# A change to a kernel

A Trainium2 kernel in raw Bass. Each change is traced through the code before it is run; then its result is given, and at the end why.

## The inputs

From the reference program:

~~~python
D_MODEL = 1024
BATCH = 1
SEQ = 512
DEPTH = 4
N_MIXERS = 3
D_FF = 4 * D_MODEL
Q_BLOCK = 128
ROPE_BASE = 10000.0
EPS = 1e-6
NEG_INF = -1e30
MLA_HEADS = 8
MLA_Q_RANK = 256
MLA_KV_RANK = 128
MLA_NOPE = 128
MLA_ROPE = 64
MLA_V = 128
SB_HEADS = 16
SB_HEAD_DIM = D_MODEL // SB_HEADS
RET_HEADS = 4
RET_KEY_DIM = D_MODEL // RET_HEADS
RET_VAL_DIM = 2 * D_MODEL // RET_HEADS
RET_CHUNK = 128
N_MLA_LAYERS = (DEPTH + 2) // 3
N_SB_LAYERS = (DEPTH + 1) // 3
N_RET_LAYERS = DEPTH // 3
DEPTH_2 = 1
HEAD_DIM = 64
ROPE_DIMS = HEAD_DIM // 4
ROPE_THETA = 500000.0
NORM_EPS = 1e-6
NEG_INF_2 = -1e30
NSA_HEADS = 8
NSA_KV_GROUPS = 2
NSA_Q_PER_KV = NSA_HEADS // NSA_KV_GROUPS
CMP_BLOCK = 32
CMP_STRIDE = 16
CMP_HIDDEN = 256
SLC_BLOCK = 64
SLC_TOPN = 16
FORCE_SCORE = 1e3
WIN = 512
NSA_QBLOCK = 64
DIL_PATTERNS = ((128, 1), (512, 4), (2048, 16))
DIL_GROUPS = len(DIL_PATTERNS)
DIL_HEADS_PER_GROUP = 4
DIL_WIDTH = DIL_HEADS_PER_GROUP * HEAD_DIM
DIL_BLOCK = 128
def setup_inputs(seed=0):
    out = dict(first_inputs(seed))
    for name, value in second_inputs(seed + 1).items():
        if name != "x":
            out[name + "_2"] = value
    return out
def setup_inputs(seed=0):
    import zlib
    import numpy as np
    out = dict(_drawn_inputs(seed))
    spreads = {}
    factors = {'mla_q_norm': 4.087,
     'ret_gn_g': 2.841,
     'norm1_g_2': 5.163,
     'nsa_q_norm_2': 8.0,
     'nsa_k_norm_2': 8.0,
     'cmp_pe_k_2': 8.0,
     'cmp_pe_v_2': 7.553,
     'dil_q_norm_2': 8.0,
     'dil_k_norm_2': 8.0,
     'norm2_g_2': 13.544}
    for name, (base, spread) in spreads.items():
        noise = np.random.default_rng([zlib.crc32(name.encode()), seed]).standard_normal(out[name].shape)
        drawn = base * np.exp(spread * noise) if base else spread * noise
        out[name] = __import__('jax').numpy.asarray(drawn.astype(out[name].dtype))
    for name, factor in factors.items():
        out[name] = (out[name] * factor).astype(out[name].dtype)
    return out
~~~

## The kernel

This version passes the check below. Parts that the changes do not touch are left out, as marked.

~~~python
from collections import Counter, namedtuple
from contextlib import ExitStack
import numpy as np
import concourse.bass as bass
from concourse import mybir
T = 512
D = 1024
P = 128
C = D // P
TB = T // P
FF = 4 * D
LAYERS = 4
# ... lines 13 to 16 left out
AHEAD = 2
LIN_BANKS = 4
MLA_H, MLA_NOPE, MLA_ROPE, MLA_V = 8, 128, 64, 128
SB_H, SB_D = 16, 64
RET_H = 4
NSA_H, NSA_G, HD = 8, 2, 64
# ... lines 23 to 28 left out
BLOCK = 16
SPARSE = 128
# ... lines 31 to 39 left out
ADA_COLS = 1536
ADA_GROUPS = 6 * D // ADA_COLS
ADA_FIRST = 2 * D
# ... lines 43 to 49 left out
UNITS = 18
STATS = 2 * UNITS
ARENA = 52
# ... lines 53 to 64 left out
MAT_WIDTHS = {"ident": P, "rot_mla": P, "rot_nsa": P, "window": P}
PHASE_WIDTHS = {
    "mla": {"causal": T},
    "sb": {"strict": P, "fill_future": P, "suffix": P, "minus_ones": P},
# ... lines 69 to 72 left out
PHASE_OFFSET = {"mla": 2 * T, "ret": 2 * T, "peer": 2 * T}
# ... lines 74 to 80 left out
def head_tiles(what):
    order = head_order()
    return sum(2 if kind == "s" else 1 for kind, _ in order[:order.index(what) + 1])
def due(step, steps, count):
    return range(step * count // steps, (step + 1) * count // steps)
# ... lines 86 to 91 stand in the diff
    f32, f16, i32, u32 = mybir.dt.float32, mybir.dt.float16, mybir.dt.int32, mybir.dt.uint32
    ACT, ALU, AX = mybir.ActivationFunctionType, mybir.AluOpType, mybir.AxisListType
    n_slots = sum(slots_of(s) for s in stages)
    ctx = ExitStack()
    with ctx:
        def sb(name, shape, dt=f32):
            return ctx.enter_context(nc.sbuf_tensor(name, shape, dt))
        def sem(name):
            return ctx.enter_context(nc.semaphore(name))
        x = sb("x", [P, C, T])
        h = sb("h", [P, C, T])
        rows = sb("rows", [P, ARENA + C + 2 + 7, T])
        arena = rows[:, 0:ARENA, :]
        y = rows[:, ARENA:ARENA + C, :]
        rinv = rows[:, ARENA + C, :]
        tmp = rows[:, ARENA + C + 1, :]
        pc = rows[:, ARENA + C + 2:ARENA + C + 9, :].rearrange("p c t -> p (c t)")
        ring = sb("ring", [P, RING, SLOT])
        halves = sb("halves", [P, RING, 2, SLOT], f16)
        lasting = sb("lasting", [P, T + P + VEC_COLS])
# ... lines 112 to 114 left out
        scalars = sb("scalars", [P, 192])
# ... lines 116 to 119 left out
        same = sb("same", [P, 8 * E2_PART], f16)
# ... lines 121 to 126 left out
        ps = ctx.enter_context(nc.psum_tensor("ps", [P, 8, T], f32))
        ident, rot_mla, rot_nsa, window = (mat[:, i, :] for i in range(4))
# ... lines 129 to 134 left out
        arena16 = arena[:, :, :].bitcast(f16).rearrange("p c (a t) -> p c a t", a=2)
# ... lines 136 to 144 left out
        def const(kind, name):
            at = PHASE_OFFSET.get(kind, 0)
            for k, w in PHASE_WIDTHS[kind].items():
                if k == name:
                    return pc[:, at:at + w]
                at += w
            raise KeyError(name)
# ... lines 152 to 156 left out
        s_phase = sem("phase_loaded")
# ... lines 158 to 190 left out
        s_ac = sem("scalar_chain")
# ... lines 192 to 207 left out
        s_pt = sem("probs_transposed")
        s_ptc = sem("probs_copied")
        s_pv = sem("mixed_values")
        s_o = sem("head_out")
        s_oh = sem("head_out_high")
# ... lines 213 to 218 stand in the diff
        s_dec = sem("decayed")
        s_gated = sem("gated")
        s_merge = sem("merged")
        s_gains = sem("head_gains")
        s_stat = sem("head_squares")
# ... lines 224 to 256 left out
        def mla_rows():
            rows = []
            for hd in range(MLA_H):
                half = slice(64 * (hd % 2), 64 * (hd % 2) + 64)
# ... lines 261 to 271 left out
        def nsa_pairs():
            pairs = []
            for j in range(4):
                for qb in range(TB):
                    q = slice(qb * P, qb * P + P)
                    n = (qb + 1) * P
                    for br in range(3):
                        pair = []
                        for g in range(NSA_G):
                            hd = 4 * g + j
                            half = slice(64 * g, 64 * g + 64)
# ... lines 283 to 292 left out
                            pair.append(Row([seg], gates[:, qb, 3 * hd + br:3 * hd + br + 1], ok, j, qb,
                                            br == 0, br == 2, arena16[:, j] if qb == TB - 1 and br == 2 else None,
                                            64 * g, 64))
                        pairs.append(pair)
            return pairs
        def dil_pairs():
            pairs = []
            for c in range(2):
                for qb in range(TB):
                    q = slice(qb * P, qb * P + P)
                    n = (qb + 1) * P
                    pair = []
                    for odd in range(2):
                        half = slice(64 * odd, 64 * odd + 64)
                        segs = []
                        for g in range(DIL_G):
                            at = 256 + 256 * g + 64 * (2 * c + odd)
                            segs.append(Seg([(arena[half, 8 + 4 * g + c, q], arena[half, 10 + 4 * g + c, 0:n])], n,
                                            const("nsa", f"dil{g}")[:, (TB - 1 - qb) * P:T],
                                            [(P, nat(kb)[:, at:at + 64]) for kb in range(qb + 1)]))
                        pair.append(Row(segs, None, None, 4 + c, qb, True, True,
                                        arena16[:, 8 + c] if qb == TB - 1 else None, 64 * odd, 64))
                    pairs.append(pair)
            return pairs
        cmp_k = arena[:, 48, 0:32]
        cmp_v = arena[:, 48, 64:192]
# ... lines 319 to 324 stand in the diff
        unit_rows = list(range(6)) + list(range(8, 20))
        unit_gains = [v("nsa_q")] * 4 + [v("nsa_k", 1), v("nsa_k", 2)]
        for g in range(DIL_G):
            unit_gains += [v("dil_q", g)] * 2 + [v("dil_k", g)] * 2
        part_rows = E2_PART * DENSE // T
        acts = rows[:, 0:2 * part_rows, :].rearrange("p c t -> p (c t)").rearrange("p (e t) -> p e t", t=DENSE)
        acts16 = acts.bitcast(f16).rearrange("p e (b a t) -> p e a b t", a=2, t=BLOCK)
# ... lines 332 to 342 left out
        digits16 = half2[:, 24 * T:25 * T].bitcast(f16).rearrange("p (a n o) -> p a n o", a=2, o=2)
        keys16 = half2[:, 25 * T:25 * T + picked].bitcast(f16).rearrange("p (g c k) -> p g c k", c=2, k=PEER_K)
        iota16_h = half2[:, 16 * T + TB * CANDS:16 * T + TB * CANDS + PEER_K // 2].bitcast(f16)
        match = half2[:, 4 * T:8 * T].bitcast(f16).rearrange("p (n a) -> p n a", a=PEER_K)
# ... lines 347 to 378 left out
        def _(sp):
# ... lines 380 to 383 left out
            def stream(lo, hi, freed=s_used):
                whole = (hi - lo) // RING if lo >= RING else 0
                if whole > 1:
                    with sp.Fori(0, whole) as i:
                        for j in range(RING):
                            sp.wait_ge(freed, i * RING + (lo + j - RING + 1))
                            sp.dma_start(ring[:, (lo + j) % RING, :], wstream[i * RING + (lo + j)])\
                                .then_inc(s_slot[(lo + j) % RING], 16)
# ... lines 392 to 394 left out
            def stream_with_ada(lo, base):
                with sp.Fori(0, ADA_GROUPS) as g:
                    for j in range(C):
                        sp.wait_ge(s_used, g * C + (lo + j - RING + 1))
                        sp.dma_start(ring[:, (lo + j) % RING, :], wstream[g * C + (lo + j)])\
                            .then_inc(s_slot[(lo + j) % RING], 16)
# ... lines 401 to 413 left out
            for n, (kind, layer) in enumerate(stages):
                end = at + slots_of((kind, layer))
# ... lines 416 to 419 left out
                elif kind in PHASE_WIDTHS:
# ... lines 421 to 425 left out
                    lo = PHASE_OFFSET.get(kind, 0)
                    wide = sum(PHASE_WIDTHS[kind].values())
                    sp.dma_start(pc[:, lo:lo + wide], phase[kind]).then_inc(s_phase, 16)
                    if kind in ("mla", "ret"):
                        sp.dma_start(pc[:, 6 * T:7 * T].bitcast(i32), positions.to_broadcast([P, T]))\
                            .then_inc(s_phase, 16)
# ... lines 432 to 451 left out
        def _(pool):
            def weights_low(j, loops=0):
                pool.wait_ge(s_whigh, loops + (j + 1))
                nc.gpsimd.tensor_tensor(halves[:, j % RING, 1, :], ring[:, j % RING, :], halves[:, j % RING, 0, :],
                                        ALU.subtract).then_inc(s_wlow, 1)
# ... lines 457 to 463 left out
            def lows(lo, hi):
                whole = (hi - lo) // RING
                if whole:
                    with pool.Fori(0, whole) as i:
                        for j in range(RING):
                            weights_low(lo + j, i * RING)
                for n in range(lo + whole * RING, hi):
                    weights_low(n)
            done, end, updates = 0, 0, 0
            for n, stage in enumerate(stages):
                if n:
                    lows(done, end + AHEAD)
                squares = y if stage[0] == "peer" else h
                for k in (0, 2):
                    pool.wait_ge(s_xsq, C * n + k + 2)
                    nc.gpsimd.tensor_tensor(squares[:, k, :], squares[:, k, :], squares[:, k + 1, :],
                                            ALU.add).then_inc(s_first_pairs, 1)
# ... lines 481 to 486 stand in the diff
                lows(done, end + AHEAD)
                done = end + AHEAD
                for k in range(POOL_ADDS):
                    pool.wait_ge(s_normed_out, C * updates + k + 1)
# ... lines 491 to 493 left out
            lows(done, first + SPLIT_AHEAD)
# ... lines 495 to 509 left out
            for stretch, count in enumerate(STEPS):
# ... lines 511 to 523 left out
        def _(pe):
# ... lines 525 to 547 left out
            def token_means(squares, place, first, last, done=s_mean):
# ... lines 549 to 551 left out
                if last:
                    mm.then_inc(done, 1)
            def token_norms(place):
                seen["minv"] += 1
                pe.wait_ge(s_minv, seen["minv"])
                for tb in range(TB):
                    mm = nc.tensor.matmul(ps[:, place, tb * P:tb * P + P], mean_inv[:, tb:tb + 1].to_broadcast([P, P]),
                                          ident, start=True, stop=True)
# ... lines 560 to 627 left out
            def row_blocks(rows, places):
# ... lines 629 to 632 left out
                for i in range(len(rows) + lag + 2):
# ... lines 634 to 643 left out
                    if lag <= i < len(rows) + lag:
# ... lines 645 to 647 left out
                        for sg in r.segs:
# ... lines 649 to 651 left out
                            src = probs(places, i - lag)
# ... lines 653 to 658 left out
                    if i >= lag + 2:
                        r = rows[i - lag - 2]
                        gi = group_of.index(r.group)
                        if r.qb == 0 and r.start and gi >= 2:
                            pe.wait_ge(s_o, base_group + gi - 1)
# ... lines 664 to 667 left out
                        todo = [(s, kb, nk, va) for s, sg in enumerate(r.segs) for kb, (nk, va) in enumerate(sg.values)]
# ... lines 669 to 671 left out
                        mm.then_inc(s_pv, 1)
# ... lines 673 to 675 left out
                pe.wait_ge(s_o, seen["group"])
# ... lines 677 to 684 left out
            def first_sums():
# ... lines 686 to 689 left out
                for j in range(2 * C):
                    nc.tensor.matmul(b[:, j:j + 1], ada_sum[:, j * P:j * P + P], ones[:, 0:1], start=(j == 0), stop=False,
                                     skip_group_check=True)
# ... lines 693 to 700 left out
            def mla(layer):
# ... lines 702 to 731 left out
                for tb in range(TB):
                    for half in range(2):
# ... lines 734 to 736 left out
                        mm.then_inc(s_used if tb == TB - 1 and half else s_tile, 1)
# ... lines 738 to 748 left out
                linear([arena16[:, k] for k in range(C)], 8, after=after)
            def ffn(layer, with_ada):
# ... lines 751 to 753 left out
                with pe.Fori(0, FF // P // 8 - 1) as i:
                    for j in range(8):
                        pe.wait_ge(s_evac, i * 8 + (t0 + j - LIN_BANKS + 1))
                        pe.wait_ge(s_wlow, i * 8 + (n0 + j + 1))
                        for k in range(C):
                            mm = split_tile(ps[:, (t0 + j) % LIN_BANKS, :], (n0 + j) % RING,
                                            slice(k * P, k * P + P), h16[:, k], k == 0, k == C - 1)
# ... lines 761 to 767 left out
                    output_norm(m)
                linear([hidden[:, k] for k in range(FF // P)], C, after=after)
            def stick_breaking():
                input_norm(h)
                linear([h16[:, k] for k in range(C)], 16, True)
# ... lines 773 to 819 stand in the diff
                input_norm(h)
                for hd in range(RET_H):
                    linear([h16[:, k] for k in range(C)], 4, hd == 0)
                    linear_tokens(1)
# ... lines 824 to 838 left out
                    for m in range(4):
                        n = seen["rv"]
                        if n >= 2:
                            pe.wait_ge(s_o, seen["group"] - 1)
# ... lines 843 to 847 left out
                        mm.then_inc(s_pv, 1)
# ... lines 849 to 853 left out
            def pair_rows(pairs, places, fill):
# ... lines 855 to 857 left out
                for i in range(n + lag + 1):
# ... lines 859 to 869 left out
                    if lag <= i < n + lag:
                        pair = pairs[i - lag]
                        at = 0
                        for s in range(len(pair[0].segs)):
                            for c, row in enumerate(pair):
# ... lines 875 to 879 left out
                                src = probs(places, 2 * (i - lag) + c)
# ... lines 881 to 887 left out
                    if i >= lag + 1:
                        pair = pairs[i - lag - 1]
                        group = pair[0].group
                        if pair[0].qb == 0 and pair[0].start and group >= 2:
                            pe.wait_ge(s_o, base_group + group - 1 - pairs[0][0].group)
                        seen["ptc"] += 2 * len(pair[0].segs)
                        pe.wait_ge(s_ptc, seen["ptc"])
                        todo = [(s, kb) for s, sg in enumerate(pair[0].segs) for kb in range(len(sg.values))]
# ... lines 896 to 903 left out
                        mm.then_inc(s_pv, 1)
# ... lines 905 to 907 left out
                pe.wait_ge(s_o, seen["group"])
            def nsa():
# ... lines 910 to 919 left out
                def turn(u, src, n):
# ... lines 921 to 929 left out
                    lo = P * (u % UNITS)
# ... lines 931 to 963 left out
                for kind in range(2):
                    for m in range(2):
                        b = bank()
                        for late in range(2):
                            w = slot()
                            src = arena16[:, 44 + 2 * kind + late].rearrange("p a (g c s) -> p a g c s", g=NSA_G, s=8)
# ... lines 970 to 1160 left out
        def _(act):
# ... lines 1162 to 1204 left out
            def mean_roots(place):
                seen["mean"] += 1
                act.wait_ge(s_mean, seen["mean"])
                nc.scalar.activation(mean_root, ps[:, place, 0:TB], ACT.Sqrt, scale=1.0 / D,
                                     bias=epsb[:, 0:1]).then_inc(s_mroot, 1)
# ... lines 1210 to 1213 left out
            def split_input(shift, squares=h, place=IN_NORM[0], first=0, begun=False):
# ... lines 1215 to 1218 left out
                for k in range(C):
                    act.wait_ge(s_scaled, seen["scaled"] + k + 1)
                    if shift is not None:
                        nc.scalar.activation(h16[:, k, 0], y[:, k, :], ACT.Identity,
                                             bias=mod[:, shift + k:shift + k + 1]).then_inc(s_hhigh, 1)
# ... lines 1224 to 1242 left out
            def row_blocks(rows, places):
# ... lines 1244 to 1246 left out
                for i in range(len(rows) + lag + 3):
                    if i < len(rows):
                        r = rows[i]
                        keys = sum(sg.keys for sg in r.segs)
                        buf = probs(places, i)[:, 0:keys]
                        act.wait_ge(s_negmax, base_row + i + 1)
                        nc.scalar.activation(buf, buf, ACT.Exp, scale=q_neg[:, r.qb:r.qb + 1],
                                             bias=row_bias[:, i % 4:i % 4 + 1],
                                             accum_out=small[:, 4 + i % 4:5 + i % 4]).then_inc(s_prob, 1)
                    if lag <= i < len(rows) + lag:
                        r = rows[i - lag]
                        if i - lag >= len(places.turned):
                            act.wait_ge(s_pv, base_pv + i - lag - len(places.turned) + 1)
                        for s, sg in enumerate(r.segs):
# ... lines 1261 to 1264 left out
                            nc.scalar.activation(turned(places, i - lag)[s][0:nk, 0:n], ps[0:nk, 3 + g % 3, 0:n],
                                                 ACT.Copy).then_inc(s_ptc, 1)
                            seen["pt"] += 1
                    if i >= lag + 3 and rows[i - lag - 3].dest is not None:
                        r = rows[i - lag - 3]
                        act.wait_ge(s_pv, base_pv + i - lag - 2)
                        nc.scalar.activation(r.dest[:, 0], ps[r.out_lo:r.out_lo + r.out_n, 6 + gi % 2, :],
                                             ACT.Copy).then_inc(s_oh, 1)
# ... lines 1273 to 1276 left out
            def mla():
# ... lines 1278 to 1289 left out
                nc.scalar.activation(arena[:, 28, :], b, ACT.Copy, scale=1.0 / W_SCALE).then_inc(s_evac, 1)
                for root, place, features in ((kv_root, KV_NORM[0], 128), (q_root, Q_MEANS, 256)):
                    seen["latmean"] += 1
                    act.wait_ge(s_latmean, seen["latmean"])
                    nc.scalar.activation(root, ps[:, place, 0:TB], ACT.Sqrt, scale=1.0 / features,
                                         bias=eps_weighted[:, 0:1]).then_inc(s_latroot, 1)
# ... lines 1296 to 1312 left out
            def ffn(with_ada):
                split_input(3 * C)
                t0, u0, r0, d0 = seen["tile"], seen["used"], seen["relu"], seen["hid"]
                with act.Fori(0, FF // P // 8) as i:
                    for j in range(8):
# ... lines 1318 to 1329 left out
                        nc.scalar.activation(hidden[:, bass.ds(i * 8 + j, 1), 0, :]
                                             .rearrange("p o t -> p (o t)"), relu, ACT.Copy).then_inc(s_hid, 1)
# ... lines 1332 to 1337 left out
                for n in range(FF // P):
                    feed(u0 + n + 1 + AHEAD)
                    if with_ada and n < ADA_PIECES:
# ... lines 1341 to 1343 left out
                        nc.scalar.activation(ada_high[:, n * D:n * D + D], ada_sum[:, n * D:n * D + D], ACT.Copy)\
# ... lines 1345 to 1352 left out
            def stick_breaking():
                split_input(0)
                for m in range(16):
                    weighted(arena[:, m, :], 1, scale=SB_D ** -0.5 if m < 8 else 1.0)
# ... lines 1357 to 1388 stand in the diff
                    use(4)
                t = seen["tile"]
                seen["tile"] += 1
                nc.scalar.activation(dst, ps[:, t % LIN_BANKS, :], ACT.Copy, scale=1.0 / W_SCALE).then_inc(s_evac, 1)
            def retention():
# ... lines 1394 to 1396 left out
                for hd in range(RET_H):
# ... lines 1398 to 1405 left out
                    for m in range(4):
                        seen["pv"] += 1
                        act.wait_ge(s_pv, seen["pv"])
                        b = ps[:, 6 + m % 2, :]
                        square(y[:, 4 + m, :], b)
                        nc.scalar.activation(y[:, m, :], b, ACT.Copy).then_inc(s_o, 1)
# ... lines 1412 to 1414 left out
            def pair_rows(pairs, places, between):
                lag, n = places.lag, len(pairs)
                base_row, base_pv, base_pt = seen["row"], seen["pv"], seen["pt"]
                for i in range(n + lag + 2):
                    between(i)
                    if i < n:
                        for c, row in enumerate(pairs[i]):
                            at = 2 * i + c
                            buf = probs(places, at)[:, 0:sum(sg.keys for sg in row.segs)]
# ... lines 1424 to 1427 left out
                    if lag <= i < n + lag:
                        pair = pairs[i - lag]
                        if 2 * (i - lag) >= len(places.turned):
                            act.wait_ge(s_pv, base_pv + i - lag - len(places.turned) // 2 + 1)
# ... lines 1432 to 1440 left out
                    if i >= lag + 2 and pairs[i - lag - 2][0].dest is not None:
                        row = pairs[i - lag - 2][0]
                        act.wait_ge(s_pv, base_pv + i - lag - 1)
                        nc.scalar.activation(row.dest[:, 0], ps[:, 5 + row.group % 2, :], ACT.Copy).then_inc(s_oh, 1)
                seen["row"] += 2 * n
                seen["pv"] += n
            def nsa():
# ... lines 1448 to 1450 left out
                for m in range(20):
# ... lines 1452 to 1457 left out
                    else:
                        for g in range(NSA_G):
                            for odd in range(2):
                                last = nc.scalar.activation(arena[64 * odd:64 * odd + 64, m, 256 * g:256 * g + 256],
                                                            b[64 * g:64 * g + 64, odd:T:2], ACT.Copy,
                                                            scale=1.0 / W_SCALE)
                        last.then_inc(s_evac, 1)
                def roots(n):
                    seen["stat"] += 1
                    act.wait_ge(s_stat, seen["stat"])
                    nc.scalar.activation(y[0:STATS, 4, 0:n], ps[0:STATS, 6, 0:n], ACT.Sqrt, scale=1.0 / HD,
                                         bias=epsb[0:STATS, 0:1]).then_inc(s_statr, 1)
# ... lines 1470 to 1636 left out
        def _(dve):
            seen = Counter()
            def link(ins):
                seen["vd"] += 1
                ins.then_inc(s_vd, 1)
                dve.wait_ge(s_vd, seen["vd"])
# ... lines 1643 to 1645 left out
            def mul(out_, a, b):
                return nc.vector.tensor_tensor(out_, a, b, ALU.mult)
# ... lines 1648 to 1704 left out
            def head_low(r, gi):
                dve.wait_ge(s_oh, seen["group"] + 1)
                nc.vector.tensor_tensor(r.dest[:, 1], ps[r.out_lo:r.out_lo + r.out_n, 6 + gi % 2, :], r.dest[:, 0],
                                        ALU.subtract).then_inc(s_o, 1)
                seen["group"] += 1
# ... lines 1710 to 1775 left out
            def angles(inv, parts=(0, 1)):
# ... lines 1777 to 1780 left out
                for i in parts:
# ... lines 1782 to 1787 left out
                    for part in TWO_PI:
                        link(nc.vector.scalar_tensor_tensor(out=r, in0=k, scalar=-part, in1=src, op0=ALU.mult,
                                                            op1=ALU.add))
                        src = r
# ... lines 1792 to 1798 left out
            def row_blocks(rows, places, between):
# ... lines 1800 to 1803 left out
                for i in range(len(rows) + lag + 4):
                    if i < len(rows):
# ... lines 1806 to 1810 left out
                        buf = probs(places, i)
# ... lines 1812 to 1828 left out
                    if 1 <= i < len(rows) + 1:
                        r = rows[i - 1]
                        keys = sum(sg.keys for sg in r.segs)
                        buf = probs(places, i - 1)[:, 0:keys]
# ... lines 1833 to 1842 left out
            def mla():
                first = seen["mla"] == 0
                for k, name in enumerate(("q_norm", "q_norm", "kv_norm")):
                    own = latent_gains[k]
                    at = v(name, 2 * seen["mla"] + k) if k < 2 else v(name, seen["mla"])
                    last = nc.vector.tensor_scalar(own, at, 1.0 / W_SCALE, None, ALU.mult)
                    if k == 2:
                        last.then_inc(s_latgain, 1)
                split_input(0, 0, begun=first)
                angles(v("inv_mla"), (0,))
                for k in range(3):
# ... lines 1854 to 1856 left out
                    nc.vector.scalar_tensor_tensor(out=latent16[:, k, 1], in0=ps[:, (seen["tile"] + k) % LIN_BANKS, :],
                                                   scalar=latent_gains[k], in1=latent16[:, k, 0], op0=ALU.mult,
                                                   op1=ALU.subtract).then_inc(s_evac, 1)
# ... lines 1860 to 1892 left out
            def ffn(with_ada):
                split_input(2, 3 * C)
                d0, base = seen["hid"], seen["ada"]
                with dve.Fori(0, FF // P // 8) as i:
                    for j in range(8):
# ... lines 1898 to 1901 left out
                        nc.vector.tensor_tensor(chunk[:, 1, :], (rinv, tmp)[j % 2][:, :], chunk[:, 0, :],
                                                ALU.subtract).then_inc(s_hidl, 1)
# ... lines 1904 to 1909 left out
                if with_ada:
                    for n in range(ADA_PIECES):
# ... lines 1912 to 1914 left out
                        nc.vector.tensor_tensor(ada_low[:, piece], ada_sum[:, piece], ada_high[:, piece],
                                                ALU.subtract).then_inc(s_adal, 1)
# ... lines 1917 to 1931 left out
            def ada_groups(m):
                for g in (2 * m - 2, 2 * m - 1):
                    seen["adag"] += 1
                    dve.wait_ge(s_adag, seen["adag"])
                    own = tmp.rearrange("p (a n) -> p a n", n=P)
                    diagonal = ident.rearrange("p (a n) -> p a n", a=1).to_broadcast([P, TB, P])
                    mul(own, ps[:, 6 + g % 2, :].rearrange("p (a n) -> p a n", n=P), diagonal).then_inc(s_adax, 1)
                    dve.wait_ge(s_adax, seen["adag"])
                    link(nc.vector.tensor_reduce(out=mod[:, TB * g:TB * g + TB], in_=own, axis=AX.X, op=ALU.add))
# ... lines 1941 to 1970 stand in the diff
                split_input(0, 0)
                angles(v("inv_ret"))
                seen["trig"] += 2
                dve.wait_ge(s_trig, seen["trig"])
                cos, sin = pc[:, 0:T], pc[:, T:2 * T]
                for hd in range(RET_H):
                    tiles(4)
                    for a in (16, 18):
                        first, second = arena[:, a, :], arena[:, a + 1, :]
                        mul(y[:, 4, :], first, cos).then_inc(s_vd, 1)
                        mul(y[:, 5, :], second, sin).then_inc(s_vd, 1)
                        mul(y[:, 6, :], second, cos).then_inc(s_vd, 1)
                        seen["vd"] += 3
                        link(mul(y[:, 7, :], first, sin))
                        nc.vector.tensor_tensor(first, y[:, 4, :], y[:, 5, :], ALU.subtract).then_inc(s_rot, 1)
# ... lines 1986 to 1988 left out
                    decay = const("ret", "decay")[:, hd * T:hd * T + T]
                    for kb in range(TB):
# ... lines 1991 to 1993 left out
                        mul(arena[:, 28 + kb, 0:w], ps[:, 4 + kb % 2, 0:w], decay[:, 0:w]).then_inc(s_dec, 1)
# ... lines 1995 to 2002 left out
            def pair_rows(pairs, places):
# ... lines 2004 to 2006 left out
                for i in range(n + lag + 3):
# ... lines 2008 to 2030 left out
                    if i >= lag + 3 and pairs[i - lag - 3][0].dest is not None:
                        row = pairs[i - lag - 3][0]
                        dve.wait_ge(s_oh, seen["group"] + 1)
                        nc.vector.tensor_tensor(row.dest[:, 1], ps[:, 5 + row.group % 2, :], row.dest[:, 0],
                                                ALU.subtract).then_inc(s_o, 1)
                        seen["group"] += 1
                    if 1 <= i < n + 1:
                        for c, row in enumerate(pairs[i - 1]):
                            rw = 2 * (i - 1) + c
                            buf = probs(places, rw)[:, 0:sum(sg.keys for sg in row.segs)]
# ... lines 2041 to 2049 left out
            def nsa():
# ... lines 2051 to 2061 left out
                dve.wait_ge(s_phase, seen["phase"])
# ... lines 2063 to 2076 left out
                def roped(u, chunk, cos_, sin_, n):
# ... lines 2078 to 2082 left out
                    mul(chunk, chunk, ps[:, 6 + u % 2, 0:n]).then_inc(s_rope, 1)
# ... lines 2084 to 2094 left out
                unit, ended, used = 0, marks["up_tl"], base + 54
# ... lines 2096 to 2368 left out
CLAMP = 40.0
LOWEST = -3.0e38
W_SCALE = 256.0
# ... lines 2372 to 2407 left out
        for hd in range(RET_H):
# ... lines 2409 to 2426 left out
        both = np.concatenate([up, a["w_up_dil_2"]], 0)
# ... lines 2428 to 2489 left out
    weights = np.concatenate([w for s in stages for w in stage_slots(s, a)], 0)
# ... lines 2491 to 2519 left out
~~~

## The check

Each version is built for the chip and then run in the instruction-level simulator with its race detector on. The run must end, and the outputs must be finite and agree with the reference within bounds. A version can fail by a data race, a semaphore race, a deadlock, NaN or inf, wrong values, a read of memory that it has not written, or a refusal by the build. The simulator fills memory that was never written with NaN and refuses most reads of bytes that still belong to an earlier tile.

## Change 1, to the kernel above

~~~diff
--- before.py
+++ after.py
@@ -86,6 +86,8 @@
 def slots_of(stage):
     return {"mla": 4 + 1 + 1 + 3 + 8, "sb": 32, "ret": 64, "ffn": 64,
             "nsa": 20 + 4 + 8 + 1 + 4 + 1 + 16 + 6 + 8, "peer": 8 + 256}[stage[0]]
+STICK = (((0, 3, 0), (0, 1, P)), ((1, 3, 0), (1, 1, P)), ((0, 2, 0), (1, 2, 2 * P)), ((0, 0, 0),), ((1, 0, 0),))
+PAIR = len(STICK)
 Seg = namedtuple("Seg", "products keys mask values")
 Row = namedtuple("Row", "segs gate ok group qb start stop dest out_lo out_n")
 def build(nc, wstream, u_rows, v_rows, ada, ada_first, vecs, mats, phase, x_in, positions, out, stages):
@@ -213,6 +215,9 @@
         s_z = sem("logits")
         s_zc = sem("logits_clamped")
         s_sp = sem("softplus")
+        s_sbc = sem("stick_constants")
+        s_logh = sem("log_high")
+        s_logl = sem("log_low")
         s_log = sem("log_one_minus")
         s_suf = sem("suffix_added")
         s_stick = sem("stick")
@@ -319,6 +324,14 @@
         cmp_h = arena[:, 48, 192:192 + 8 * 32].rearrange("p (a c) -> p a c", a=8)
         def nat(kb):
             return arena[:, 20 + 2 * kb:22 + 2 * kb, :].rearrange("p a t -> p (a t)")
+        stick_e = [y[:, i, :] for i in range(4)]
+        stick_soft = [y[:, 4 + i, :] for i in range(4)]
+        stick_log16 = arena16[:, 28:28 + 2 * PAIR]
+        stick_a = arena[:, 28 + 2 * PAIR:28 + 4 * PAIR, :]
+        whole16 = tmp.bitcast(f16)
+        suffix16, minus16 = whole16[:, 0:P], whole16[:, P:2 * P]
+        fill16, ident16 = [tmp.bitcast(mybir.dt.bfloat16)[:, at * P:at * P + P] for at in (2, 3)]
+        stick_at = {(c, kb): (u, slice(at, at + T - kb * P)) for u, unit in enumerate(STICK) for c, kb, at in unit}
         def next_layer(at):
             return any(s[1] == at + 1 and s[1] < LAYERS for s in stages)
         spreads = arena[0:STATS, 28:33, :].rearrange("p c t -> p (c t)")
@@ -481,6 +494,14 @@
                 if n == 0:
                     lows(0, AHEAD)
                 done = end + AHEAD
+                if stage[0] == "sb":
+                    lows(done, end + 24 + AHEAD)
+                    done = end + 24 + AHEAD
+                    for n in range(SB_H // 2 * PAIR):
+                        pool.wait_ge(s_logh, n + 1)
+                        pair = stick_log16[:, PAIR * (n // PAIR % 2) + n % PAIR]
+                        nc.gpsimd.tensor_tensor(pair[:, 1], stick_soft[n % 4], pair[:, 0], ALU.subtract)\
+                            .then_inc(s_logl, 1)
                 end += slots_of(stage)
                 if stage[0] in ("nsa", "peer"):
                     continue
@@ -773,47 +794,67 @@
                 linear_tokens(2)
                 pe.wait_ge(s_evac, seen["tile"])
                 wait(s_phase, "phase")
-                jobs = [(hd, kb) for hd in range(SB_H) for kb in (3, 2, 1, 0)]
-                def logits(n):
-                    hd, kb = jobs[n]
-                    half = slice(64 * (hd % 2), 64 * (hd % 2) + 64)
-                    if n >= 6:
-                        pe.wait_ge(s_stick, n - 5)
-                    nc.tensor.matmul(ps[:, n % 6, 0:T - kb * P], arena[half, 8 + hd // 2, kb * P:kb * P + P],
-                                     arena[half, hd // 2, kb * P:T], start=True, stop=True,
-                                     skip_group_check=True).then_inc(s_z, 1)
-                def suffix(n):
-                    hd, kb = jobs[n]
-                    w = T - kb * P
-                    pe.wait_ge(s_log, n + 1)
-                    b = ps[:, n % 6, :]
-                    nc.tensor.matmul(b[:, 0:w], const("sb", "suffix"), h[:, 4 * (hd % 2) + kb, 0:w], start=False, stop=False,
-                                     skip_group_check=True)
-                    for later in range(kb + 1, TB):
-                        nc.tensor.matmul(b[:, (later - kb) * P:w], const("sb", "minus_ones"),
-                                         h[:, 4 * (hd % 2) + later, 0:T - later * P],
-                                         start=False, stop=False, skip_group_check=True)
-                    nc.tensor.matmul(b[:, 0:P], ident, const("sb", "fill_future"), start=False, stop=True,
-                                     skip_group_check=True).then_inc(s_suf, 1)
-                def mixed(hd):
-                    pe.wait_ge(s_stick, 4 * hd + 4)
-                    if hd >= 2:
-                        pe.wait_ge(s_o, hd - 1 + seen["group"])
-                    lo = 64 * (hd % 2)
+                pe.wait_ge(s_sbc, 4)
+                def logits(p, units):
+                    for u in units:
+                        n = PAIR * p + u
+                        if n >= 6:
+                            pe.wait_ge(s_stick, n - 5)
+                    for s in range(max(len(STICK[u]) for u in units)):
+                        for u in units:
+                            for c, kb, at in STICK[u] if len(units) == 1 else STICK[u][s:s + 1]:
+                                half = slice(64 * c, 64 * c + 64)
+                                nc.tensor.matmul(ps[:, (PAIR * p + u) % 6, at:at + T - kb * P],
+                                                 arena[half, 8 + p, kb * P:kb * P + P], arena[half, p, kb * P:T],
+                                                 start=(at == 0), stop=False, skip_group_check=True)
+                        if len(units) == 1:
+                            break
+                    for u in units:
+                        for c, kb, at in STICK[u]:
+                            mm = nc.tensor.matmul(ps[:, (PAIR * p + u) % 6, at:at + P], ident16, fill16, start=False,
+                                                  stop=False, skip_group_check=True)
+                        mm.then_inc(s_z, 1)
+                def logs(p, c, kb):
+                    unit, cols = stick_at[c, kb]
+                    return [stick_log16[:, PAIR * (p % 2) + unit, i, cols] for i in range(2)]
+                def suffix(p, u):
+                    pe.wait_ge(s_logl, PAIR * p + max(u, 2) + 1)
+                    b = ps[:, (PAIR * p + u) % 6, :]
+                    todo = [(suffix16, at, part) for c, kb, at in STICK[u] for part in logs(p, c, kb)]
+                    todo += [(minus16, at + (later - kb) * P, part) for c, kb, at in STICK[u]
+                             for later in range(kb + 1, TB) for part in logs(p, c, later)]
+                    for k, (matrix, at, part) in enumerate(todo):
+                        mm = nc.tensor.matmul(b[:, at:at + part.shape[-1]], matrix, part, start=False,
+                                              stop=(k == len(todo) - 1), skip_group_check=True)
+                    mm.then_inc(s_suf, 1)
+                def mixed(p):
+                    pe.wait_ge(s_stick, PAIR * p + PAIR)
+                    if p >= 2:
+                        pe.wait_ge(s_o, p - 1 + seen["group"])
                     for kb in range(TB):
-                        mm = nc.tensor.matmul(ps[lo:lo + 64, 6 + hd % 2, kb * P:T],
-                                              nat(kb)[:, hd * 64:hd * 64 + 64],
-                                              y[:, 4 * (hd % 2) + kb, 0:T - kb * P],
-                                              start=(kb == 0), stop=(kb == TB - 1), skip_group_check=True)
+                        for c in range(2):
+                            unit, cols = stick_at[c, kb]
+                            mm = nc.tensor.matmul(ps[64 * c:64 * c + 64, 6 + p % 2, kb * P:T],
+                                                  nat(kb)[:, (2 * p + c) * 64:(2 * p + c) * 64 + 64],
+                                                  stick_a[:, PAIR * (p % 2) + unit, cols],
+                                                  start=(kb == 0), stop=(kb == TB - 1), skip_group_check=True)
                     mm.then_inc(s_pv, 1)
-                for n in range(len(jobs) + 4):
-                    if n < len(jobs):
-                        logits(n)
-                    if 2 <= n < len(jobs) + 2:
-                        suffix(n - 2)
-                    if n >= 7 and (n - 7) % 4 == 0 and (n - 7) // 4 < SB_H:
-                        mixed((n - 7) // 4)
-                seen["group"] += SB_H
+                for p in range(SB_H // 2 + 1):
+                    last = p == SB_H // 2
+                    if not last:
+                        logits(p, (0, 1))
+                    if p:
+                        suffix(p - 1, 3)
+                        suffix(p - 1, 4)
+                    if not last:
+                        logits(p, (2,))
+                        logits(p, (3, 4))
+                    if p:
+                        mixed(p - 1)
+                    if not last:
+                        for u in range(3):
+                            suffix(p, u)
+                seen["group"] += SB_H // 2
                 pe.wait_ge(s_o, seen["group"])
                 linear([arena16[:, k] for k in range(C)], 8, after=output_norm)
             def retention():
@@ -1357,32 +1398,39 @@
                 for half in range(2):
                     for tb in range(TB):
                         tokens_copy(arena[:, 20 + 2 * tb + half, :], tb)
-                jobs = [(hd, kb) for hd in range(SB_H) for kb in (3, 2, 1, 0)]
                 nc.scalar.preload_act_table_set("natural_log_exp_and_others")
-                for n in range(len(jobs) + 5):
-                    if n < len(jobs):
-                        hd, kb = jobs[n]
-                        e = arena[:, 28 + kb, 0:T - kb * P]
-                        act.wait_ge(s_zc, n + 1)
-                        nc.scalar.activation(e, e, ACT.Exp).then_inc(s_ac, 1)
-                        seen["ac"] += 1
-                        act.wait_ge(s_ac, seen["ac"])
-                        nc.scalar.activation(e, e, ACT.Ln, bias=1.0).then_inc(s_sp, 1)
-                    if 2 <= n < len(jobs) + 2:
-                        hd, kb = jobs[n - 2]
-                        if hd >= 2 and kb == 3:
-                            act.wait_ge(s_pv, seen["pv"] + hd - 1)
-                        act.wait_ge(s_suf, n - 1)
-                        w = T - kb * P
-                        nc.scalar.activation(y[:, 4 * (hd % 2) + kb, 0:w], ps[:, (n - 2) % 6, 0:w], ACT.Exp)\
-                            .then_inc(s_stick, 1)
-                    if n >= 8 and n % 4 == 0:
-                        hd = n // 4 - 2
-                        lo = 64 * (hd % 2)
-                        act.wait_ge(s_pv, seen["pv"] + hd + 1)
-                        nc.scalar.activation(arena16[lo:lo + 64, hd // 2, 0], ps[lo:lo + 64, 6 + hd % 2, :],
-                                             ACT.Copy).then_inc(s_oh, 1)
-                seen["pv"] += SB_H
+                def softplus(p, u):
+                    n = PAIR * p + u
+                    buf = stick_e[n % 4]
+                    act.wait_ge(s_zc, n + 1)
+                    nc.scalar.activation(buf, buf, ACT.Exp).then_inc(s_ac, 1)
+                    seen["ac"] += 1
+                    act.wait_ge(s_ac, seen["ac"])
+                    nc.scalar.activation(buf, buf, ACT.Ln, bias=1.0).then_inc(s_sp, 1)
+                def weights(p, u):
+                    if u == 0 and p >= 2:
+                        act.wait_ge(s_pv, seen["pv"] + p - 1)
+                    act.wait_ge(s_suf, PAIR * p + u + 1)
+                    nc.scalar.activation(stick_a[:, PAIR * (p % 2) + u, :], ps[:, (PAIR * p + u) % 6, :], ACT.Exp)\
+                        .then_inc(s_stick, 1)
+                for p in range(SB_H // 2 + 1):
+                    last = p == SB_H // 2
+                    if not last:
+                        softplus(p, 0)
+                        softplus(p, 1)
+                    if p:
+                        weights(p - 1, 3)
+                        weights(p - 1, 4)
+                    if not last:
+                        for u in range(2, PAIR):
+                            softplus(p, u)
+                    if p:
+                        act.wait_ge(s_pv, seen["pv"] + p)
+                        nc.scalar.activation(arena16[:, p - 1, 0], ps[:, 6 + (p - 1) % 2, :], ACT.Copy).then_inc(s_oh, 1)
+                    if not last:
+                        for u in range(3):
+                            weights(p, u)
+                seen["pv"] += SB_H // 2
                 output()
             def tokens_copy(dst, tb):
                 if tb == 0:
@@ -1941,30 +1989,41 @@
             def stick_breaking():
                 base = seen["used"]
                 split_input(0, 0)
+                dve.wait_ge(s_phase, seen["phase"])
+                for dst, src in ((suffix16, const("sb", "suffix")), (minus16, const("sb", "minus_ones")),
+                                 (fill16, const("sb", "fill_future")), (ident16, ident)):
+                    nc.vector.tensor_copy(dst, src).then_inc(s_sbc, 1)
                 tiles(16 + 8)
-                dve.wait_ge(s_phase, seen["phase"])
-                jobs = [(hd, kb) for hd in range(SB_H) for kb in (3, 2, 1, 0)]
-                for n in range(len(jobs) + 6):
-                    if n < len(jobs):
-                        hd, kb = jobs[n]
-                        w = T - kb * P
-                        dve.wait_ge(s_z, n + 1)
-                        nc.vector.tensor_scalar(arena[:, 28 + kb, 0:w], ps[:, n % 6, 0:w], CLAMP, None, ALU.min)\
-                            .then_inc(s_zc, 1)
-                    if n >= 9 and n % 4 == 1:
-                        hd = n // 4 - 2
-                        lo = 64 * (hd % 2)
-                        head_low(Row(None, None, None, None, None, None, None, arena16[lo:lo + 64, hd // 2], lo, 64),
-                                 hd)
-                    if 1 <= n < len(jobs) + 1:
-                        hd, kb = jobs[n - 1]
-                        w = T - kb * P
-                        if hd >= 2 and kb == 3:
-                            dve.wait_ge(s_suf, 4 * (hd - 1))
-                        dve.wait_ge(s_sp, n)
-                        dst, e, z = h[:, 4 * (hd % 2) + kb, :], arena[:, 28 + kb, :], ps[:, (n - 1) % 6, :]
-                        link(nc.vector.tensor_tensor(dst[:, 0:w], e[:, 0:w], z[:, 0:w], ALU.max))
-                        mul(dst[:, 0:P], dst[:, 0:P], const("sb", "strict")).then_inc(s_log, 1)
+                def clamped(p, u):
+                    n = PAIR * p + u
+                    dve.wait_ge(s_z, n + 1)
+                    nc.vector.tensor_scalar(stick_e[n % 4], ps[:, n % 6, :], CLAMP, None, ALU.min).then_inc(s_zc, 1)
+                def softplus(p, u):
+                    n = PAIR * p + u
+                    dve.wait_ge(s_sp, n + 1)
+                    if u == 0 and p >= 2:
+                        dve.wait_ge(s_suf, PAIR * (p - 1))
+                    if n >= 4:
+                        dve.wait_ge(s_logl, n - 3)
+                    dst = stick_soft[n % 4]
+                    link(nc.vector.tensor_tensor(dst, stick_e[n % 4], ps[:, n % 6, :], ALU.max))
+                    nc.vector.tensor_copy(stick_log16[:, PAIR * (p % 2) + u, 0], dst).then_inc(s_logh, 1)
+                for p in range(SB_H // 2 + 1):
+                    last = p == SB_H // 2
+                    if not last:
+                        for u in (0, 1):
+                            clamped(p, u)
+                        for u in (0, 1):
+                            softplus(p, u)
+                        for u in range(2, PAIR):
+                            clamped(p, u)
+                        for u in range(2, PAIR):
+                            softplus(p, u)
+                    if p:
+                        dve.wait_ge(s_oh, seen["group"] + 1)
+                        nc.vector.tensor_tensor(arena16[:, p - 1, 1], ps[:, 6 + (p - 1) % 2, :], arena16[:, p - 1, 0],
+                                                ALU.subtract).then_inc(s_o, 1)
+                        seen["group"] += 1
                 output(1)
             def retention():
                 base = seen["used"]
~~~

### Trace

1. The hunks, in order.
- `STICK`, `PAIR = 5`: five units per head pair, each 512 columns (128+384, 128+384, 256+256, 512, 512).
- New semaphores `s_sbc`, `s_logh`, `s_logl`.
- New views: `stick_e` = y rows 0-3, `stick_soft` = y rows 4-7, `stick_log16` = arena rows 28-37, `stick_a` = rows 38-47, four 16-bit matrices in `tmp`, `stick_at`.
- GpSimd: weight lows for 24 slots first, then 40 low halves of the logs.
- TensorE: `logits`, `suffix`, `mixed` per pair; banks `n % 6` and `6 + p % 2`.
- ScalarE: `softplus`, `weights`, one copy per pair.
- VectorE: four constant copies, `clamped`, `softplus`, low half of the output.

2. Space and constants. Rows 28-47 lie below `ARENA = 52` and above `nat(3)` (rows 26-27). The four matrices take bytes 0-255, 256-511, 512-767, 768-1023 of `tmp`, disjoint. They are written after `dve.wait_ge(s_phase, ...)`, and TensorE passes `pe.wait_ge(s_sbc, 4)` before the first read. Whether `tiles` or `split_input` touch `tmp`, and the value of `fill_future`, are left out.

3. GpSimd weights. With `end` at the stage start, the lows run through slot `end + 25`, covering the 16 + 8 slots used before attention. The later `lows(done, end + AHEAD)` continues from `done`. The subtract reads and writes SBUF only, after `s_logh >= n + 1`. The inner `n` shadows the stage index, which `enumerate` restores on the next trip.

4. PSUM groups. In a two-part unit the part with `at == 0` comes first and carries the start flag; the second part uses other columns, finds its bits clear and overwrites. The Trainium skill, "PSUM — Partial Sum Buffer", gives this idiom as working for disjoint columns. Fill and suffix matmuls then add onto set bits. In `mixed`, c = 0 and c = 1 write different quadrants, each started at kb = 0 over all 512 columns.

5. Row tiles. The same page warns that two row tiles writing one bank and quadrant together collide. In `logits(p, (0, 1))` and `(3, 4)`, c = 0 and c = 1 go to different banks. In `logits(p, (2,))` the unit `((0, 2, 0), (1, 2, 2 * P))` issues both back to back with no wait: rows 0-63 into columns 0-255 and rows 64-127 into columns 256-511 of one bank, all 128 partitions. This is a hazard on the chip from p = 0, bank 2; whether the simulator's detector reports it is not shown. It stays open as a possible fault.

6. Can the queues make progress? p = 0: `s_z` reaches 5 without waits. VectorE `clamped(0,4)` needs only `s_z`; `softplus(0,4)` needs `s_logl >= 1`, which follows `s_logh >= 1`. `suffix(0,0)` needs `s_logl >= 3`. p = 1: `logits(1,(0,1))` has n = 6 and needs `s_stick >= 1` from `weights(0,0)`, which needs `suffix(0,0)`, issued earlier. `logits(1,(3,4))` has n = 9 and needs `s_stick >= 4`; `weights(0,3)` follows `softplus(1,1)` and needs `suffix(0,3)`, issued earlier. p = 8: only `suffix(7,3)`, `suffix(7,4)`, `mixed(7)` and the copies remain. Totals are 40 for the unit semaphores and 8 for `s_pv`, `s_oh`, `s_o`. No cycle.

7. Log reads in `suffix`. Units 0 and 1 read their own logs and those of units 0-2 (`later` blocks 2 and 3); `max(u, 2) + 1` covers that. Units 3 and 4 wait for counts 4 and 5 of the pair, covering all blocks read. Reuse two pairs later is behind `s_suf >= PAIR * (p - 1)`, which is 5 at p = 2, the last suffix of pair 0. The GpSimd write inherits this through `s_logh`.

8. Banks 0-5. VectorE reads bank `n % 6` twice, the second before `s_logh`, hence before `suffix` writes. ScalarE reads it after `s_suf`; the next `logits` waits for `s_stick >= n - 5`, the reader of unit n − 6. Banks 6-7: ScalarE after `s_pv`, VectorE after `s_oh`, rewrite after `s_o >= p - 1 + group`. `stick_a` reuse is behind `s_pv + p - 1`, and `stick_soft` reuse behind `s_logl >= n - 3`. The output overwrites arena row p − 1, the queries of that pair, after `mixed(p - 1)`. All ordered.

9. `stick_e` has four buffers and a pair has five units. Per unit, VectorE `clamped` writes `stick_e[n % 4]`, ScalarE rewrites it in place, and VectorE `softplus` reads it. `clamped` waits only on `s_z`. VectorE order for p = 0: clamped 0, 1; softplus 0, 1; clamped 2, 3, 4; softplus 2, 3, 4. Buffers 0, 1, 0, 1, then 2, 3, 0. Unit 4 reuses buffer 0, whose last reader is `softplus(0,0)`, finished by `link`. Safe.

10. p = 1: clamped 5, 6 use buffers 1, 2, whose readers (units 1, 2) were linked. Clamped 7, 8, 9 use 3, 0, 1, previous holders 3, 4, 5, all read and linked earlier. At most three units are live together, so four buffers suffice; p = 7 (units 35-39: 3, 0, 1, 2, 3) behaves alike. The ScalarE write of a previous holder is covered by `s_sp`. This suspicion closes.

11. The first use of y. `split_input` has ScalarE reading `y[:, k, :]`; the projections depend on it, and `s_z` follows them. After the loop, `output(1)` follows `s_o`; its body is left out.

12. Values. Fill is now added before softplus, so masked logits give exp → 0, Ln(1) = 0, max(0, fill) = 0, replacing the removed `strict` multiply. The final exponent holds logit + fill + suffix sums as before. Logs split into f16 high and low halves against exact f16 matrices. Offsets agree: for (0,1) at 128, later = 2 lands at 256 with width 256, later = 3 at 384 with width 128. `stick_at` widths match `kb * P:T`. Every unit writes all 512 columns, so the full-width reads see written data.

13. Same-engine neighbours. The cast into `stick_log16` follows `link`. ScalarE Ln follows Exp through `s_ac`. `s_log` loses both its increment and its wait. Each new semaphore has one producer engine. The counts are absolute, which fits one stick-breaking layer, (4 + 1) // 3 = 1.

14. Step 5 again, for the timing of the two writes. The Trainium skill, "TensorE: Matmul & The Clock Gate", states that matmuls on distinct row groups run concurrently, starting a few nanoseconds apart, so queue order does not separate them. The branch `len(units) == 1` issues both parts of unit 2 adjacently, and no semaphore stands between them. In the earlier code heads of different halves wrote different banks. This is a new pairing, present in every schedule: two row tiles, one bank, all four quadrants.

15. Weighing. Semaphore counts, buffer reuse, accumulation flags and values all close. One access does not: the two row-tile matmuls of unit 2 into one bank, first at p = 0 in bank 2. The check counts a PSUM bank conflict as a data race, and no printed line orders the pair. The forecast is a data race there, with a real chance of a pass if the detector treats TensorE queue order as enough.

Verdict before the run: it fails with a data race (chance of passing: 42 in 100).

### Result

The version failed with a data race.

~~~text
PsumBankConflict: PSUM bank conflict (core 0): PE WRITE(ps) and the earlier PE WRITE(ps) both use PSUM bank 2, partitions 0-31, and nothing orders them: the earlier instruction is PE instruction #2994 and engine PE is only synchronized with PE instructions through #2985. PSUM collision: two Tensor Engine matmuls from different row tiles (stationary operands at SBUF partitions 0 and 64, tiling mode 64x128) write the same PSUM bank quadrant (partitions 0-127 and 0-127) without ordering. The PE array runs different row tiles of one tiling mode concurrently; on trn2 this is NRT error 1004 (PSUM_COLLISION) at 4 or more fp32 columns per matmul and silently wrong sums at 1-2 columns.
Prior Instruction I-6247 :  PE Matmult out=[dt.float32@ps_set+1024:[[4096, 128], [1, 256]]] in=[dt.float32@rows_set+256:[[35328, 64], [1, 256]], dt.float32@rows_set+4352:[[35328, 64], [1, 128]]] start_tensor_calc=True stop_tensor_calc=False tile_size=(64, 128) tile_position=(0, 0) 
Current Instruction I-6248 :  PE Matmult out=[dt.float32@ps_set+1280:[[4096, 128], [1, 256]]] in=[dt.float32@rows_set+2261248:[[35328, 64], [1, 256]], dt.float32@rows_set+2265344:[[35328, 64], [1, 128]]] start_tensor_calc=False stop_tensor_calc=False tile_size=(64, 128) tile_position=(64, 0) 
~~~

## Trying a fix

Steps 5 and 14 found this. Prior I-6247 writes columns 0-255 of bank 2 from row 0; current I-6248 writes 256-511 from row 64: `STICK[2]` at p = 0. A repair can make TensorE wait for the first part's completion; the 1280 columns per head make one shared bank unavoidable in five full units.

~~~diff
--- before.py
+++ after.py
@@ -217,4 +217,5 @@
         s_sp = sem("softplus")
         s_sbc = sem("stick_constants")
+        s_zhalf = sem("logits_first_half")
         s_logh = sem("log_high")
         s_logl = sem("log_low")
@@ -805,7 +806,11 @@
                             for c, kb, at in STICK[u] if len(units) == 1 else STICK[u][s:s + 1]:
                                 half = slice(64 * c, 64 * c + 64)
-                                nc.tensor.matmul(ps[:, (PAIR * p + u) % 6, at:at + T - kb * P],
-                                                 arena[half, 8 + p, kb * P:kb * P + P], arena[half, p, kb * P:T],
-                                                 start=(at == 0), stop=False, skip_group_check=True)
+                                if len(units) == 1 and c == 1:
+                                    pe.wait_ge(s_zhalf, p + 1)
+                                mm = nc.tensor.matmul(ps[:, (PAIR * p + u) % 6, at:at + T - kb * P],
+                                                      arena[half, 8 + p, kb * P:kb * P + P], arena[half, p, kb * P:T],
+                                                      start=(at == 0), stop=False, skip_group_check=True)
+                                if len(units) == 1 and c == 0:
+                                    mm.then_inc(s_zhalf, 1)
                         if len(units) == 1:
                             break
~~~

The increment sits on the first matmul of unit 2, so `s_zhalf >= p + 1` means that its write has finished before row tile 64 starts. Each of the eight pairs adds one, with no other producer, so the wait cannot lock. The fills that follow use all 128 rows, another tiling mode. The risks are one more semaphore and faults that the early stop hid: the left-out `output`, uses of `tmp`, and the mask values. These weigh less than the closed race. Chance of passing: 80 in 100.

The patched version passed the check.

The run confirms that the wait on `s_zhalf` orders unit 2's two score matmuls, and that the check finds no second fault behind them; the patched version was not run on a chip. It cures the fault and keeps the five packed units. It gives up the overlap of those two matmuls. Units 0, 1, 3 and 4 hold one head each, so the code shows no other place to mend.

## Why change 1 failed

The deciding rule is in the Trainium skill, "PSUM — Partial Sum Buffer": different row tiles may not access one bank at the same time, and software must synchronise them. In the original kernel each job had one score matmul in bank `n % 6`, and reuse stood behind `pe.wait_ge(s_stick, n - 5)`. At 256 columns per matmul a chip would raise error 1004 (not run).

The trace in hindsight. Step 14 decided it, building on step 5. The result settles the doubt of steps 5 and 15: the detector does not accept TensorE queue order across row tiles of one tiling mode that write the same PSUM bank and quadrant.

Step 14 holds a false sentence: "heads of different halves wrote different banks". Job 0 (head 0) and job 6 (head 1) both wrote bank 0, kept apart by `pe.wait_ge(s_stick, n - 5)`.

Step 12 rested on the unprinted values of `fill_future`, `suffix` and `minus_ones`; steps 2 and 11 on left-out bodies of `tiles`, `split_input` and `output`. The patched version leaves all of these as they were, and its pass bears them out as far as the check goes. Step 6 says "only" too soon: at p = 8 `weights(7, 3)` and `weights(7, 4)` remain on ScalarE as well, which does not change its finding of no cycle. The trace named no second fault, and the run of the patched version showed none.

To carry over. When a change packs several matmul outputs into one PSUM bank, compare the start partitions of their operands: two different row tiles of one tiling mode writing the same bank and quadrant need a wait or an explicit drain between them, even on disjoint columns.
